# A change to a kernel

A Trainium2 kernel in Tile for eight cores. Each change is traced through the code before it is run; then its result is given, and at the end why.

## The inputs

From the reference program:

~~~python
D_MODEL = 1024
BATCH = 1
SEQ = 2048
DEPTH = 2
GRID_W = 64
CTX_LEN = 256
EPS = 1e-6
POOL_GROUPS = 4
POOL_WINDOWS = (2, 4, 8, 16)
POOL_WIDTH = D_MODEL // 4
POOL_GROUP_DIM = POOL_WIDTH // POOL_GROUPS
HEAD_DIM = 128
N_Q_HEADS = (D_MODEL - POOL_WIDTH) // HEAD_DIM
N_KV_HEADS = 2
ATT_WIDTH = N_Q_HEADS * HEAD_DIM
KV_WIDTH = N_KV_HEADS * HEAD_DIM
Q_BLOCK = 128
ROPE_THETA = 10000.0
ROPE_FREQS = HEAD_DIM // 4
EVEN_SPLITS = (POOL_WIDTH, 2 * POOL_WIDTH, 2 * POOL_WIDTH + ATT_WIDTH,
               2 * POOL_WIDTH + ATT_WIDTH + KV_WIDTH, 2 * POOL_WIDTH + ATT_WIDTH + 2 * KV_WIDTH)
EVEN_IN = 2 * POOL_WIDTH + 2 * ATT_WIDTH + 2 * KV_WIDTH
EVEN_MIX = POOL_WIDTH + ATT_WIDTH
HY_ORDER = 2
HY_WIDTH = 3 * D_MODEL // 4
HY_EMB = 33
HY_BANDS = (HY_EMB - 1) // 2
HY_HIDDEN = 64
HY_DECAY_TARGET = 1e-2
HY_FAST_DECAY = 0.3
HY_SLOW_DECAY = 1.5
FN_WIDTH = D_MODEL - HY_WIDTH
ODD_IN = (HY_ORDER + 2) * HY_WIDTH + 2 * FN_WIDTH
ODD_MIX = HY_WIDTH + FN_WIDTH
~~~

The reference program's inputs, by name, type and shape, before any split over the cores:

~~~text
x: bfloat16 [1, 2048, 1024]
c: bfloat16 [1, 1024]
ctx: bfloat16 [1, 256, 1024]
c_ctx: bfloat16 [1024]
w_mod: bfloat16 [2, 1024, 3072]
b_mod: bfloat16 [2, 3072]
norm_g: bfloat16 [2, 1024]
ev_w_in: bfloat16 [1, 1024, 2560]
ev_w_out: bfloat16 [1, 1024, 1024]
pool_w: bfloat16 [1, 4, 64, 64]
pool_scale: bfloat16 [1, 256]
q_norm_g: bfloat16 [1, 128]
k_norm_g: bfloat16 [1, 128]
od_w_in: bfloat16 [1, 1024, 3584]
od_w_out: bfloat16 [1, 1024, 1024]
hy_conv_w: bfloat16 [1, 3, 2304]
hy_conv_b: bfloat16 [1, 2304]
hy_w1: bfloat16 [1, 33, 64]
hy_b1: bfloat16 [1, 64]
hy_w2: bfloat16 [1, 64, 64]
hy_b2: bfloat16 [1, 64]
hy_w3: bfloat16 [1, 64, 3072]
hy_freq: bfloat16 [1, 64]
hy_skip: bfloat16 [1, 2, 768]
fn_w: bfloat16 [1, 256, 256]
final_g: bfloat16 [1024]
~~~

## The kernel

This version passes the check below. Parts that the changes do not touch are left out, as marked.

~~~python
import math
import numpy as np
import ml_dtypes
import concourse.bass as bass
import concourse.tile as tile
from concourse import mybir
BF = mybir.dt.bfloat16
FH = mybir.dt.float16
F32 = mybir.dt.float32
ALU = mybir.AluOpType
ACTF = mybir.ActivationFunctionType
AX = mybir.AxisListType
RG = [list(range(8))]
ALLAX = ("core_a", "core_b", "hbm")
NBF = ml_dtypes.bfloat16
DBG = None
def input_shard_spec():
    return {
        "x": (None, ALLAX, None),
        "ctx": (None, ALLAX, None),
        "w_mod": (None, None, ALLAX),
        "b_mod": (None, ALLAX),
    }
def _rope_consts():
    inv = 10000.0 ** (-np.arange(32, dtype=np.float64) / 32)
    t = np.arange(2048)
    row, col = t // 64, t % 64
    ang = np.stack([row[:, None] * inv, col[:, None] * inv], 1)
    cos = np.repeat(np.cos(ang)[:, :, None, :], 2, 2).reshape(2048, 128)
    sin = np.repeat(np.sin(ang)[:, :, None, :], 2, 2).reshape(2048, 128)
    cs = np.zeros((8, 128, 2, 288), np.float32)
    for r in range(8):
        cs[r, :, 0, :256] = cos[r * 256:(r + 1) * 256].T
        cs[r, :, 1, :256] = sin[r * 256:(r + 1) * 256].T
        cs[r, :, 0, 256:] = 1.0
    rot = np.zeros((128, 128), np.float32)
    for a in range(2):
        for f in range(32):
            i0, i1 = a * 64 + f, a * 64 + 32 + f
            rot[i1, i0] = -1.0
            rot[i0, i1] = 1.0
    return cs, rot
def _pool_consts():
    b = np.zeros((8, 128, 4, 3, 256), np.float32)
    for r in range(8):
        for g, w in enumerate((2, 4, 8, 16)):
            for j in range(256):
                t = r * 256 + j
                lo, hi = max(0, t - w // 2), min(2048, t + w // 2)
                c = 1.0 / (hi - lo)
                for s in range(lo, hi):
                    l = s - r * 256
                    v = c - (1.0 if s == t else 0.0)
                    if 0 <= l < 256:
                        b[r, l % 128, g, l // 128, j] += v
                    else:
                        rr, off = s // 256, s % 256
                        e = off if off < 8 else 8 + (off - 248)
                        b[r, rr * 16 + e, g, 2, j] += v
    return b.reshape(8, 128, 4 * 3 * 256)
def _edge_sel():
    s = np.zeros((8, 8, 4), np.float32)
    m = np.ones((8, 128, 2), np.float32)
    for r in range(8):
        if r > 0:
            s[r, r - 1, 0] = 1.0
        else:
            m[r, :, 0] = 0.0
        if r < 7:
            s[r, r + 1, 3] = 1.0
        else:
            m[r, :, 1] = 0.0
    return s, m
def _fft_consts():
    a16 = np.arange(16)
    a32 = np.arange(32)
    def stage_a(na):
        a = np.arange(na)
        w = np.zeros((na, 32))
        for r in range(32):
            f1 = r if r <= 16 else r - 16
            ph = 2 * np.pi * a * f1 / 32
            w[:, r] = np.cos(ph) if r <= 16 else -np.sin(ph)
        return w
    fa16 = np.zeros((8, 16, 8, 32))
# ... lines 86 to 99 left out
    for r in range(32):
        f1 = r if r <= 16 else r - 16
        ph = 2 * np.pi * a16 * f1 / 32
        if r == 0 or r == 16:
            v = np.cos(ph)
        elif r < 16:
            v = 2 * np.cos(ph)
        else:
            v = -2 * np.sin(ph)
        for c in range(4):
            wi[c, r, c, :] = v / 4096
    ga = np.zeros((16, 16))
    for r in range(16):
        f1 = r if r <= 8 else r - 8
        ph = 2 * np.pi * a16 * f1 / 16
        ga[:, r] = np.cos(ph) if r <= 8 else -np.sin(ph)
    fg = np.zeros((8, 16, 8, 16))
    for c in range(8):
        fg[c, :, c, :] = ga
    gb = np.zeros((128, 16, 3, 128))
    for f1 in range(16):
        th = 2 * np.pi * ((b[:, None] * (f1 + 16 * f2[None, :])) % 2048) / 2048
        gb[:, f1, 0] = np.cos(th)
        gb[:, f1, 1] = -np.sin(th)
        gb[:, f1, 2] = np.sin(th) if f1 <= 8 else -np.cos(th)
    return (fa16.reshape(128, 256), fa32.reshape(128, 128), fb.reshape(128, -1), ib.reshape(128, -1),
            wi.reshape(128, 64), fg.reshape(128, 128), gb.reshape(128, -1))
def _filter_consts():
    L = 2048
# ... lines 129 to 148 left out
def _fn_cs():
    k = np.arange(256)
    th = 2 * np.pi * (np.outer(k, k) % 256) / 256
    n = 1.0 / math.sqrt(2048.0 * 256.0)
    return np.stack([np.cos(th) * n, np.sin(th) * n], 1).reshape(256, 512)
def kernel(tc, ins, outs):
    nc = tc.nc
    dbg = DBG
    def inl(name, arr, dt=NBF):
        return nc.inline_tensor(np.ascontiguousarray(np.asarray(arr).astype(dt)), name=name)
    pid = nc.partition_id()
    cs_np, rot_np = _rope_consts()
    fa16, fa32, fb, ib, wi, fg, gb = _fft_consts()
# ... lines 162 to 176 left out
    evn = [0]
    from contextlib import ExitStack
    with ExitStack() as st:
        st.enter_context(nc.allow_low_precision("bf16 intermediates"))
        st.enter_context(nc.allow_non_contiguous_dma(reason="small parameter loads"))
        cp = st.enter_context(tc.sbuf_pool(name="const", bufs=1))
        wk = st.enter_context(tc.sbuf_pool(name="work", bufs=2))
        dp = st.enter_context(tc.tile_pool(name="dram", bufs=1, space=bass.MemoryType.DRAM))
        pp = st.enter_context(tc.psum_pool(name="psum", bufs=1))
        def ps(shape, dt=F32, tag="s", name="ps"):
            bufs = {"s": 5, "t": 2, "o": 1}[tag]
            return pp.tile(shape, dt, tag=tag, name=name, bufs=bufs)
        def T(shape, dt=BF, name="t", tag=None, pool=None, **kw):
            return (pool or cp).tile(shape, dt, name=name, tag=tag or name, **kw)
        def RING(shape, name, dt=BF):
            return cp.tile(shape, dt, name=name, tag="ring", bufs=4)
        def BIG(shape, name, dt=BF):
            return cp.tile(shape, dt, name=name, tag="big6", bufs=4)
        def evac(out_ap, in_ap):
            evn[0] += 1
            if evn[0] % 2:
                nc.scalar.copy(out_ap, in_ap)
            else:
                nc.vector.tensor_copy(out_ap, in_ap)
        def dump(name, ap):
            if dbg is not None and name in dbg:
                shape = list(ap.shape)
                d = nc.dram_tensor("dbg_" + name, shape, ap.dtype)
                nc.sync.dma_start(out=d[tuple(slice(None) for _ in shape)], in_=ap)
        man = ExitStack()
        man.enter_context(tc.manual_schedule(engines={mybir.EngineType.PE, mybir.EngineType.Activation, mybir.EngineType.DVE, mybir.EngineType.Pool, mybir.EngineType.SP}))
        sync = nc.sync
        cc_raw = T([128, 2, 8], name="cc_raw")
        bm = T([1, 2, 384], name="bm")
        nc.scalar.dma_start(out=cc_raw[:, 0, :], in_=ins["c"][0, :].rearrange("(p k) -> p k", k=8))
        nc.scalar.dma_start(out=cc_raw[:, 1, :], in_=ins["c_ctx"][:].rearrange("(p k) -> p k", k=8))
        wm = RING([128, 2, 8, 384], "wm")
        sync.dma_start(out=wm[:, 0, :, :], in_=ins["w_mod"][0, :, :].rearrange("(p k) n -> p k n", k=8))
        sync.dma_start(out=bm[:], in_=ins["b_mod"][:, :].unsqueeze(0))
        emb = wk.tile([33, 2, 2, 256], BF, name="emb", tag="sqj")
        sync.dma_start(out=emb[:].rearrange("p a b c -> p (a b c)"), in_=d_emb[bass.ds(pid, 1), :, :].rearrange("o p f -> (o p) f"))
        w1s = T([33, 64], name="w1s")
        w2s = T([128, 64], name="w2s")
# ... lines 220 to 232 left out
        for a, nm in enumerate(("hy_freq", "hy_b1", "hy_b2")):
            for i in range(2):
                nc.gpsimd.dma_start(out=rows[92 + a:93 + a, 64 * i:64 * (i + 1)], in_=ins[nm][0:1, :])
        sync.dma_start(out=rows[16:70, :], in_=ins["hy_conv_w"][0, :, :].rearrange("t (j p) -> (t j) p", p=128))
        sync.dma_start(out=rows[70:88, :], in_=ins["hy_conv_b"][0, :].rearrange("(j p) -> j p", p=128))
        sync.dma_start(out=rows[88:90, :], in_=ins["pool_scale"][0, :].rearrange("(j p) -> j p", p=128))
        FA16, FA32, WI, FG, ID, rot = sm[:, 0:256], sm[:, 256:384], sm[:, 384:448], sm[:, 448:576], sm[:, 576:704], sm[:, 704:832]
        w0v = ins["ev_w_in"][0, :, :].rearrange("(k p) n -> p k n", p=128)
        Wkv = RING([128, 8, 768], "Wkv")
        sync.dma_start(out=Wkv[:, :, 0:256], in_=w0v[:, :, 1280:1536])
        ones_b = T([128, 128], name="ones_b")
# ... lines 244 to 251 left out
        def rpow(out_ap, ss_ap, inv_n, post=1.0):
            p, n = ss_ap.shape
            tmp = wk.tile([128, 16], F32, name="rpt")
            nc.vector.tensor_scalar(tmp[:p, :n], ss_ap, inv_n / (post * post), 1e-6 / (post * post), op0=ALU.mult, op1=ALU.add)
            nc.gpsimd.tensor_tensor(out_ap, tmp[:p, :n], nhalf[:p, :n], op=ALU.pow)
        cth = wk.tile([128, 2, 8], F32, name="cth")
        nc.scalar.activation(cth[:], cc_raw[:], ACTF.Tanh, scale=0.5)
        cth2 = wk.tile([128, 2, 8], F32, name="cth2")
        nc.vector.tensor_scalar(cth2[:], cth[:], 0.5, 0.5, op0=ALU.mult, op1=ALU.add)
        cc = T([128, 8, 2], name="cc")
        nc.vector.tensor_tensor(cc[:].rearrange("p k s -> p s k"), cth2[:], cc_raw[:], op=ALU.mult)
        modp = T([128, 2, 2, 8, 2], F32, name="modp")
        gateb = T([128, 2, 1024], FH, name="gateb")
        m_alls = [None, None]
        def modulate_mm(l):
            m_loc = T([2, 384], FH, name="m_loc%d" % l)
            pm = ps([2, 384], tag="t")
            for k in range(8):
                nc.tensor.matmul(pm[:], cc[:, k, :], wm[:, l, k, :], start=(k == 0), stop=False)
            nc.tensor.matmul(pm[:], ones_b[0:1, 0:2], bm[0:1, l, :], start=False, stop=True)
            nc.vector.tensor_copy(m_loc[:], pm[:])
            return m_loc
        def modulate_x(l, m_loc):
            m_all = T([2, 8, 384], FH, name="m_all%d" % l, tag=("bigB", "hkT")[l])
            m_alls[l] = m_all
            with tc.collective(replica_groups=RG, shared_outs=[m_all[:]], sems=1) as c_:
                inc = c_.remote_dma_broadcast_einops(m_all[:], m_loc[:], remote_sem=c_.sems[0], repeat="R p f -> S p R f")
                c_.wait_inc(c_.sems[0], inc, acquire=[m_all[:]])
        def mrow(l, t):
            n0 = t * 128
            return m_alls[l][0:2, n0 // 384, n0 % 384:n0 % 384 + 128]
        def modparams(l):
            pm = ps([128, 16, 2], tag="t")
            for t in range(16):
                nc.tensor.matmul(pm[:, t, :], mrow(l, t), IDH[0:2, 0:2], start=True, stop=True)
            nc.vector.tensor_copy(modp[:, l, 0, :, :], pm[:, 0:8, :])
            sc1 = wk.tile([128, 8, 2], F32, name="sc1")
            nc.vector.tensor_scalar(sc1[:], pm[:, 8:16, :], 1.0, None, op0=ALU.add)
            nc.vector.tensor_tensor(modp[:, l, 1, :, :], sc1[:], prm[:, l * 8:(l + 1) * 8].unsqueeze(2).to_broadcast([128, 8, 2]), op=ALU.mult)
        def gates(l):
            for hh in range(2):
                pm = ps([128, 512], tag="t")
                for t in range(4):
                    nc.tensor.matmul(pm[:, t * 128:(t + 1) * 128], selg[:], mrow(l, 16 + hh * 4 + t), start=True, stop=True)
                nc.scalar.copy(gateb[:, l, hh * 512:(hh + 1) * 512], pm[:])
        m_loc0 = modulate_mm(0)
        sq_junk = wk.tile([128, 1024], BF, name="sqj", tag="sqj")
        for q in range(2):
            nc.scalar.activation(sq_junk[:], xt[:, q, :], ACTF.Square, accum_out=ss[:, q:q + 1])
        nc.scalar.activation(sq_junk[0:32, :], cxt[:], ACTF.Square, accum_out=ss[0:32, 2:3])
        rs = T([128, 4], F32, name="rs")
        rpow(rs[:, 0:3], ss[:, 0:3], 1.0 / 1024)
        modulate_x(0, m_loc0)
        nc.gpsimd.memset(Wkv[0:1, 0, 256:257], 0.0)
        sync.dma_start(out=Wkv[:, :, 256:512], in_=w0v[:, :, 1536:1792])
        sync.dma_start(out=Wkv[:, :, 512:768], in_=w0v[:, :, 0:256])
        cs = T([128, 2, 288], F32, name="cs", tag="cs")
        sync.dma_start(out=cs[:], in_=d_cs[bass.ds(pid, 1), :, :].rearrange("o p (a t) -> p (o a) t", a=2))
        w3s = T([128, 2, 96], name="w3s")
        sk0 = T([1, 2, 96], name="sk0")
        for o in range(2):
            for h in range(2):
                for i in range(2):
                    c0 = (o * 2 + i) * 768
                    sync.dma_start(out=w3s[64 * i:64 * (i + 1), o, h * 48:(h + 1) * 48].rearrange("p (j c) -> p j c", c=8),
                                   in_=ins["hy_w3"][0, :, c0:c0 + 768].rearrange("p (j s) -> p j s", s=128)[:, :, bass.ds(pid * 8 + h * 64, 8)])
                sync.dma_start(out=sk0[:, o, h * 48:(h + 1) * 48].rearrange("p (j c) -> p j c", c=8),
                               in_=ins["hy_skip"][0, o:o + 1, :].rearrange("p (j s) -> p j s", s=128)[:, :, bass.ds(pid * 8 + h * 64, 8)])
        Wq = RING([128, 8, 768], "Wq")
        sync.dma_start(out=Wq[:], in_=w0v[:, :, 512:1280])
        Wb = RING([128, 8, 768], "Wb")
        sync.dma_start(out=Wb[:], in_=w0v[:, :, 1792:2560])
        IDH = T([128, 128], FH, name="IDH")
        nc.vector.tensor_copy(IDH[:], ID)
        IDF = T([128, 128], F32, name="IDF")
        nc.vector.tensor_copy(IDF[:], ID)
        prm = T([128, 95], F32, name="prm")
        pp_ = ps([128, 95], BF, tag="o")
        nc.tensor.transpose(pp_[:], rows[:], ID[0:95, 0:95])
        nc.vector.tensor_copy(prm[:], pp_[:])
# ... lines 332 to 336 left out
        def u_h2a():
            fpf_ = fpf
            nc.vector.tensor_scalar(fpf_[:, 0:1], prm[:, 92:93], 1.0 / (2 * math.pi), None, op0=ALU.mult)
            nc.vector.tensor_scalar(fpf_[:, 1:3], prm[:, 93:95], fpf_[:, 0:1], None, op0=ALU.mult)
            p1 = ps([128, 256], tag="t")
            for i in range(2):
                for hl in range(2):
                    nc.tensor.matmul(p1[64 * i:64 * (i + 1), :], w1s[:], emb[:, i, hl, :], start=(hl == 0), stop=(hl == 1))
            sin_layer(h1f[:], p1[:], 1)
            nc.vector.tensor_copy(h1h[:], h1f[:])
            nc.vector.tensor_tensor(h1l[:], h1f[:], h1h[:], op=ALU.subtract)
        def u_h2b():
            p2 = ps([128, 256], tag="t")
            for i in range(2):
                sl = slice(64 * i, 64 * (i + 1))
                nc.tensor.matmul(p2[sl, :], w2s[sl, :], h1h[sl, :], start=True, stop=False)
                nc.tensor.matmul(p2[sl, :], w2s[sl, :], h1l[sl, :], start=False, stop=True)
            sin_layer(h2l[:], p2[:], 2)
        fpf = T([128, 4], F32, name="fpf")
        MAGIC = 12582912.0
        def sin_layer(out_t, pmm, bcol):
            u = wk.tile([128, 256], F32, name="fu", tag="sth")
            nc.vector.tensor_scalar(u[:], pmm, fpf[:, 0:1], fpf[:, bcol:bcol + 1], op0=ALU.mult, op1=ALU.add)
            r = wk.tile([128, 256], F32, name="fr", tag="tg")
            nc.vector.tensor_scalar(r[:], u[:], MAGIC, None, op0=ALU.add)
            nc.vector.scalar_tensor_tensor(u[:], r[:], MAGIC, u[:], op0=ALU.subtract, op1=ALU.subtract)
            nc.scalar.activation(out_t, u[:], ACTF.Sin, scale=-6.2831850)
        h1f = wk.tile([128, 256], F32, name="h1f", tag="tg")
        h1h = T([128, 256], name="h1h")
# ... lines 366 to 371 left out
        decay = fbuf[0:96, 2048:6144].rearrange("p (a n) -> p a n", a=2)
        with tc.collective(replica_groups=RG, shared_outs=[h2a], sems=1) as c_:
            inc = c_.remote_dma_broadcast_einops(h2a, h2l[:], remote_sem=c_.sems[0], repeat="R p f -> S p R f")
            c_.wait_inc(c_.sems[0], inc, acquire=[h2a])
        hT = T([128, 8, 288], FH, name="hT", tag="hT")
        pts = []
# ... lines 378 to 401 left out
        KV = T([128, 1088], FH, name="KV", tag="KV")
# ... lines 403 to 407 left out
        for h in range(2):
# ... lines 409 to 412 left out
            kb = wk.tile([128, 288], FH, name="qb", tag="qb")
            nc.scalar.copy(kb[:], pk[:])
            sq = wk.tile([128, 288], BF, name="qsq", tag="qsq")
# ... lines 416 to 418 left out
        def vproj(t, c0, n, out_ap, eng):
            m = 128 if t < 2 else 32
            pv = ps([128, 256], tag="t")
            for k in range(8):
                nc.tensor.matmul(pv[0:m, :], hT[:, k, t * 128:t * 128 + m], Wkv[:, k, c0:c0 + 256], start=(k == 0), stop=(k == 7))
            if eng:
                nc.vector.tensor_copy(out_ap, pv[0:m, :])
            else:
                nc.scalar.copy(out_ap, pv[0:m, :])
        vproj(0, 256, 256, KV[:, 576:832], 0)
        for h in range(2):
# ... lines 430 to 434 left out
            t1 = wk.tile([128, 288], F32, name="qt1", tag="qt1")
            nc.vector.tensor_tensor(t1[:], pks[h][:], Ct[:, 1, :], op=ALU.mult)
            t2 = wk.tile([128, 288], F32, name="qt2", tag="qt2")
# ... lines 438 to 446 left out
        ed_in = dp.tile([48, 256], FH, name="ed_in")
        ed_out = dp.tile([8, 48, 256], FH, name="ed_out")
# ... lines 449 to 465 left out
        with tc.collective(replica_groups=RG, shared_outs=[KVa[:], edv], sems=2) as c_:
            i1 = c_.remote_dma_broadcast_einops(KVa[:], KV[:], remote_sem=c_.sems[0], repeat="R p f -> S p R f")
            i2 = c_.remote_dma_broadcast_einops(edv, ed_in[:, :].rearrange("a b -> (a b)"), remote_sem=c_.sems[1], repeat="R c -> S (R c)")
            c_.wait_inc(c_.sems[0], i1, acquire=[KVa[:]])
            c_.wait_inc(c_.sems[1], i2, acquire=[edv])
        nc.gpsimd.memset(wm[0:1, 1, 0, 0:1], 0.0)
        sync.dma_start(out=wm[:, 1, :, :], in_=ins["w_mod"][1, :, :].rearrange("(p k) n -> p k n", k=8))
        qT = T([128, 6, 256], FH, name="qT", tag="qT")
        qss = ps([128, 16], tag="o")
        pend = None
        def q_rest(h, pk, kb, sq):
            pr = ps([128, 256])
            nc.tensor.matmul(pr[:], rotg[:, 0, :], kb[:, 0:256], start=True, stop=True)
            for t in range(2):
                nc.tensor.matmul(qss[:, h * 2 + t:h * 2 + t + 1], sq[:, t * 128:(t + 1) * 128], ones_b[:, 0:1], start=True, stop=True)
            t1 = wk.tile([128, 288], F32, name="qt1", tag="qt1")
            nc.vector.tensor_tensor(t1[:, 0:256], pk[:], Ct[:, 0, 0:256], op=ALU.mult)
            t2 = wk.tile([128, 288], F32, name="qt2", tag="qt2")
            nc.vector.tensor_tensor(t2[:, 0:256], pr[:], cs[:, 1, 0:256], op=ALU.mult)
            nc.vector.tensor_tensor(qT[:, h, :], t1[:, 0:256], t2[:, 0:256], op=ALU.add)
        for h in range(6):
# ... lines 487 to 489 left out
            kb = wk.tile([128, 288], FH, name="qb", tag="qb")
            nc.scalar.copy(kb[:, 0:256], pk[:])
            sq = wk.tile([128, 288], BF, name="qsq", tag="qsq")
# ... lines 493 to 505 left out
        CV = T([128, 2, 256], FH, name="CV")
# ... lines 507 to 519 left out
        def silu2(out_ap, in_ps, n, tag):
            th = wk.tile([128, 512], F32, name="sth", tag="sth")
            nc.scalar.activation(th[:, 0:n], in_ps, ACTF.Tanh, scale=0.5)
            nc.vector.scalar_tensor_tensor(out_ap, th[:, 0:n], 1.0, in_ps, op0=ALU.add, op1=ALU.mult)
        def kslice(h, b):
            if b < 4:
                return [(i * 256, KVa[:, 2 * b + i, h * 288:h * 288 + 256]) for i in range(2)]
            return [(0, KVa[:, :, h * 288 + 256:h * 288 + 288])]
        def vtile(h, kt):
            if kt < 16:
                return KVa[:, kt // 2, 576 + (kt % 2) * 256 + h * 128:576 + (kt % 2) * 256 + (h + 1) * 128]
            return CV[:, kt - 16, h * 128:(h + 1) * 128]
        bg = T([128, 2, 768], name="bg", tag="bg")
# ... lines 533 to 536 left out
        def silu_pair(out_ap, pv_ap, n):
            th = wk.tile([128, 512], F32, name="sth", tag="sth")
            nc.scalar.activation(th[:, 0:n], pv_ap, ACTF.Tanh, scale=0.5)
            yield
            nc.vector.scalar_tensor_tensor(out_ap, th[:, 0:n], 1.0, pv_ap, op0=ALU.add, op1=ALU.mult)
        def u_bg(t, c0, c1, tag="t"):
            pv = ps([128, 512], tag=tag)
            for k in range(8):
                nc.tensor.matmul(pv[:, 0:c1 - c0], hT[:, k, t * 128:(t + 1) * 128], Wb[:, k, c0:c1], start=(k == 0), stop=(k == 7))
            yield
            yield from silu_pair(bg[:, t, c0:c1], pv[:, 0:c1 - c0], c1 - c0)
        def u_ag(g):
            pv = ps([128, 256], tag="t")
            for k in range(8):
                nc.tensor.matmul(pv[:], wap[:, k * 256 + g * 128:k * 256 + (g + 1) * 128], hT[:, k, 0:256], start=(k == 0), stop=(k == 7))
            yield
            yield from silu_pair(ag[:, g, :], pv[:], 256)
        def u_pool(cg):
# ... lines 555 to 561 left out
            dT = wk.tile([128, 256], FH, name="dT", tag="qb")
# ... lines 563 to 566 left out
            nc.vector.scalar_tensor_tensor(yT[:, cg, :], py[:], psc[:, cg:cg + 1], ag[:, cg, :], op0=ALU.mult, op1=ALU.mult)
        def u_gate(l, hh):
            pm = ps([128, 512], tag="t")
            for t in range(4):
                nc.tensor.matmul(pm[:, t * 128:(t + 1) * 128], selg[:], mrow(l, 16 + hh * 4 + t), start=True, stop=True)
            yield
            nc.scalar.activation(gateb[:, l, hh * 512:(hh + 1) * 512], pm[:], ACTF.Copy, scale=0.5)
        def u_modp(l):
            yield
            yield
            modparams(l)
        def drain(g):
            for _ in g:
                pass
# ... lines 581 to 591 left out
        FB = T([128, 17, 3, 128], name="FB")
# ... lines 593 to 595 left out
        for hh in range(2):
            w_ = RING([128, 8, 512], "wo0")
            sync.dma_start(out=w_[:], in_=wov[:, :, hh * 512:(hh + 1) * 512])
            wo0.append(w_)
        w1v = ins["od_w_in"][0, :, :].rearrange("(k p) n -> p k n", p=128)
        W1 = {}
        def ldw1(nm, c0, c1):
            W1[nm] = RING([128, 8, c1 - c0], "W1" + nm)
            nc.sync.dma_start(out=W1[nm][:], in_=w1v[:, :, c0:c1])
        ldw1("v", 0, 768)
        ldw1("f", 3072, 3584)
        M = ps([128, 512], tag="o")
        def att_mm(h, q, b):
            sb = ps([128, 512]) if b < 4 else M[:, 0:256]
            for (o, kap) in kslice(h // 3, b):
                nc.tensor.matmul(sb[:, o:o + 256], qT[:, h, q * 128:(q + 1) * 128], kap, start=True, stop=True)
            return sb
        class Step:
            pass
        def att_max(s_, b):
            n = 512 if b < 4 else 256
            nc.vector.reduce_max(s_.mx5[:, b:b + 1], s_.S[b][:, 0:n], axis=AX.X)
        def att_bias(s_):
            mx = wk.tile([128, 2], F32, name="mx")
            hq = s_.h * 2 + s_.q
            nc.vector.reduce_max(mx[:, 0:1], s_.mx5[:, 0:5], axis=AX.X)
            nc.vector.tensor_scalar(mx[:, 1:2], mx[:, 0:1], nrq[:, hq:hq + 1], None, op0=ALU.mult)
            s_.mx = mx
        def att_exp(s_, b0, b1):
            hq = s_.h * 2 + s_.q
            if b0 == 0:
                s_.P = BIG([128, 2304], "P", FH)
                s_.l5 = wk.tile([128, 8], F32, name="l5")
            for b in range(b0, b1):
                n = 512 if b < 4 else 256
                nc.scalar.activation(s_.P[:, b * 512:b * 512 + n], s_.S[b][:, 0:n], ACTF.Exp, bias=s_.mx[:, 1:2], scale=rq[:, hq:hq + 1], accum_out=s_.l5[:, b:b + 1])
        def new_step(h, q):
            s_ = Step()
            s_.h, s_.q, s_.S = h, q, []
            s_.mx5 = wk.tile([128, 8], F32, name="mx5")
            return s_
        def att_T(s_, g3):
            if g3 == 0:
                s_.PT = BIG([128, 18, 128], "PT", FH)
            pt = ps([128, 6, 128], FH, tag="t")
            for i in range(6):
                kt = g3 * 6 + i
                nc.tensor.transpose(pt[:, i, :], s_.P[:, kt * 128:(kt + 1) * 128], IDH[:])
            return pt
        def att_pv(s_):
            po = M[:, 256:384]
            for kt in range(18):
                nc.tensor.matmul(po, s_.PT[:, kt, :], vtile(s_.h // 3, kt), start=(kt == 0), stop=(kt == 17))
            s_.po = po
        def att_norm(s_):
            li = wk.tile([128, 2], F32, name="li")
            nc.vector.reduce_sum(li[:, 0:1], s_.l5[:, 0:5], axis=AX.X)
            nc.vector.reciprocal(li[:, 1:2], li[:, 0:1])
            s_.yb = wk.tile([128, 128], FH, name="yb")
            nc.vector.scalar_tensor_tensor(s_.yb[:], s_.po, li[:, 1:2], bg[:, s_.q, s_.h * 128:(s_.h + 1) * 128], op0=ALU.mult, op1=ALU.mult)
        def att_yT(s_):
            pt = ps([128, 128], FH, tag="t")
            nc.tensor.transpose(pt[:], s_.yb[:], IDH[:])
            nc.vector.tensor_scalar(yT[:, 2 + s_.h, s_.q * 128:(s_.q + 1) * 128], pt[:], 0.5, None, op0=ALU.mult)
        x1 = T([128, 2, 1024], F32, name="x1")
        def u_wo(q, hh, n2):
            c0 = hh * 512 + n2 * 256
            pw_ = ps([128, 256], tag="t")
            for k in range(8):
                nc.tensor.matmul(pw_[:], yT[:, k, q * 128:(q + 1) * 128], wo0[hh][:, k, n2 * 256:(n2 + 1) * 256], start=(k == 0), stop=(k == 7))
            yield
            yield
            tg = wk.tile([128, 512], F32, name="tg", tag="tg")
            nc.vector.tensor_tensor(tg[:, 0:256], pw_[:], gateb[:, 0, c0:c0 + 256], op=ALU.mult)
            nc.gpsimd.tensor_tensor(x1[:, q, c0:c0 + 256], tg[:, 0:256], xt[:, q, c0:c0 + 256], op=ALU.add)
        steps = [(h, q) for q in range(2) for h in range(6)]
        fill = {1: [u_ag(0)], 2: [u_ag(1)], 3: [u_pool(0)], 4: [u_pool(1)], 5: [u_modp(1)], 6: [u_gate(1, 0)], 7: [u_gate(1, 1)],
# ... lines 673 to 682 left out
        for i_ in range(len(steps)):
            fl = fill.get(i_, [])
            def phase():
                for f in fl:
                    next(f, None)
            def smm(b):
                if nxt:
                    nxt.S.append(att_mm(nxt.h, nxt.q, b))
            def smax(b):
                if nxt:
                    att_max(nxt, b)
# ... lines 694 to 711 left out
            smm(4)
            nn = new_step(*steps[i_ + 2]) if i_ + 2 < len(steps) else None
            if nn:
                nn.S.append(att_mm(nn.h, nn.q, 0))
# ... lines 716 to 731 left out
        man = st.enter_context(ExitStack())
        man.enter_context(tc.manual_schedule(engines={mybir.EngineType.SP}))
        for hh in range(2):
            for n2 in range(2):
                drain(u_wo(1, hh, n2))
        dump("x1", x1[:])
        ldw1("g", 2304, 3072)
        ldw1("x1", 768, 1536)
        fcs = T([128, 2, 512], name="fcs", tag="cxt")
        nc.sync.dma_start(out=fcs[:], in_=d_fcs[:, :].rearrange("(k p) n -> p k n", p=128))
        fw = T([128, 2, 256], name="fw", tag="uF")
        nc.sync.dma_start(out=fw[:], in_=ins["fn_w"][0, :, :].rearrange("(k p) n -> p k n", p=128))
        FM = T([128, 2, 512], name="FM")
# ... lines 745 to 751 left out
        for q in range(2):
            sqj = wk.tile([128, 1024], BF, name="sqj", tag="sqj")
            nc.scalar.activation(sqj[:], x1[:, q, :], ACTF.Square, accum_out=ss1[:, q:q + 1])
        rs1 = T([128, 2], F32, name="rs1")
        rpow(rs1[:], ss1[:], 1.0 / 1024)
        xn1 = T([128, 2, 1024], FH, name="xn1", tag="yT")
        for q in range(2):
            nc.vector.tensor_scalar(xn1[:, q, :], x1[:, q, :], rs1[:, q:q + 1], None, op0=ALU.mult)
        Ee = T([8, 2, 1024], FH, name="Ee", tag="xt")
        with tc.collective(replica_groups=RG, shared_outs=[Ee[:]], sems=1) as c_:
            i1 = c_.remote_dma_broadcast_einops(Ee[:, 0, :], xn1[0:1, 0, :], remote_sem=c_.sems[0], repeat="R p d -> S (R p) d")
            i2 = c_.remote_dma_broadcast_einops(Ee[:, 1, :], xn1[127:128, 1, :], remote_sem=c_.sems[0], repeat="R p d -> S (R p) d")
            c_.wait_inc(c_.sems[0], i1 + i2, acquire=[Ee[:]])
        hT1 = T([128, 8, 258], FH, name="hT1", tag="hT")
        for k2 in range(4):
# ... lines 767 to 771 left out
            for kk in range(2):
                k = k2 * 2 + kk
                if kk == 0:
                    nc.scalar.activation(hT1[:, k, 1:257], pt[:, kk, :], ACTF.Identity, bias=modp[:, 1, 0, k, 0:1], scale=modp[:, 1, 1, k, 0:1])
                else:
                    nc.vector.tensor_scalar(hT1[:, k, 1:257], pt[:, kk, :], modp[:, 1, 1, k, 0:1], modp[:, 1, 0, k, 0:1], op0=ALU.mult, op1=ALU.add)
        pe = ps([128, 8, 2])
        for k in range(8):
            nc.tensor.matmul(pe[:, k, :], Ee[:, 1, k * 128:(k + 1) * 128], selt[:, 0:2], start=True, stop=False)
            nc.tensor.matmul(pe[:, k, :], Ee[:, 0, k * 128:(k + 1) * 128], selt[:, 2:4], start=False, stop=True)
        e1 = wk.tile([128, 8, 2], F32, name="e1")
        nc.vector.tensor_tensor(e1[:], pe[:], modp[:, 1, 1, :, 0:1].to_broadcast([128, 8, 2]), op=ALU.mult)
        e2 = wk.tile([128, 8, 2], F32, name="e2")
        nc.vector.tensor_tensor(e2[:], e1[:], modp[:, 1, 0, :, 0:1].to_broadcast([128, 8, 2]), op=ALU.add)
        nc.vector.tensor_tensor(hT1[:, :, 0:258:257], e2[:], mskt[:].unsqueeze(1).to_broadcast([128, 8, 2]), op=ALU.mult)
        psk = ps([96, 2], tag="o")
# ... lines 788 to 791 left out
        hkd = [dp.tile([96, 4096], BF, name="hkd%d" % o) for o in range(2)]
        nrm = T([96, 2, 4], F32, name="nrm")
        for o in range(2):
            hk = [BIG([96, 2048], "hk") for i in range(2)]
            for i in range(2):
                for ch in range(4):
# ... lines 798 to 800 left out
                hj = wk.tile([96, 1024], BF, name="hj", tag="sqj")
                for c2 in range(2):
                    nc.scalar.activation(hj[:], hk[i][:, c2 * 1024:(c2 + 1) * 1024], ACTF.Abs, accum_out=nrm[:, o, i * 2 + c2:i * 2 + c2 + 1])
            nr = wk.tile([96, 4], F32, name="nr")
            nc.vector.reduce_sum(nr[:, 0:1], nrm[:, o, :], axis=AX.X)
            nc.vector.tensor_scalar(nr[:, 1:2], nr[:, 0:1], 1e-6, None, op0=ALU.add)
            nc.vector.reciprocal(nr[:, 2:3], nr[:, 1:2])
            k0 = wk.tile([96, 1], F32, name="k0")
            nc.vector.scalar_tensor_tensor(k0[:], hk[0][:, 0:1], nr[:, 2:3], skt[:, o:o + 1], op0=ALU.mult, op1=ALU.add)
            for i in range(2):
                nc.vector.tensor_scalar(hk[i][:], hk[i][:], nr[:, 2:3], None, op0=ALU.mult)
            nc.vector.tensor_copy(hk[0][:, 0:1], k0[:])
            nc.vector.memset(hk[1][:, 0:1], 0.0)
            for i in range(2):
                nc.gpsimd.dma_start(out=hkd[o][:, i * 2048:(i + 1) * 2048], in_=hk[i][:])
        def proj(nm, col, lo, hi):
            p_ = ps([128, 258])
            for k in range(8):
                nc.tensor.matmul(p_[:, 0:hi - lo], W1[nm][:, k, col:col + 128], hT1[:, k, lo:hi], start=(k == 0), stop=(k == 7))
            return p_
        gt = T([128, 8, 256], name="gt", tag="xt")
        Fd = dp.tile([64, 2048], BF, name="Fd")
        def a2a(src, nj, dst):
            dview = dst[:, :].rearrange("(j i) t -> j i t", i=16)
            with tc.collective(replica_groups=RG, shared_outs=[dview], sems=1) as c_:
                i1 = c_.remote_dma_broadcast_einops(dview, src, remote_sem=c_.sems[0], rearrange="R (S i) j t -> S j i (R t)", sizes={"S": 8, "i": 16, "R": 8})
                c_.wait_inc(c_.sems[0], i1, acquire=[dview])
        def conv_group(g):
            U = T([128, 6, 256], name="U%d" % g, tag=("qT", "bg", "qT")[g])
            for j in range(6):
                p_ = proj(("v", "x1", "x2")[g], j * 128, 0, 258)
                jj = g * 6 + j
                t1 = wk.tile([128, 256], F32, name="cv1", tag="qt1")
                nc.scalar.activation(t1[:], p_[:, 1:257], ACTF.Identity, bias=prm[:, 70 + jj:71 + jj], scale=prm[:, 34 + jj:35 + jj])
                t2 = wk.tile([128, 256], F32, name="cv2", tag="qt2")
                nc.vector.scalar_tensor_tensor(t2[:], p_[:, 0:256], prm[:, 16 + jj:17 + jj], t1[:], op0=ALU.mult, op1=ALU.add)
                nc.vector.scalar_tensor_tensor(U[:, j, :], p_[:, 2:258], prm[:, 52 + jj:53 + jj], t2[:], op0=ALU.mult, op1=ALU.add)
            D = dp.tile([96, 2048], BF, name="D%d" % g)
            dview = D[:, :].rearrange("(h j c) t -> h j c t", h=2, c=8)
            with tc.collective(replica_groups=RG, shared_outs=[dview], sems=1) as c_:
                i1 = sum(c_.remote_dma_broadcast_einops(dview[h], U[h * 64:(h + 1) * 64], remote_sem=c_.sems[0], rearrange="R (S c) j t -> S j c (R t)") for h in range(2))
                c_.wait_inc(c_.sems[0], i1, acquire=[dview])
            Z = T([128, 12, 128], name="Z%d" % g, tag=("cs", "Ct", "kk_t")[g])
            nc.gpsimd.dma_start(out=Z[:], in_=D[:, :].rearrange("(q c) (a b) -> (c a) q b", c=8, b=128))
            return Z
        def gproj(js):
            for j in js:
                p_ = proj("g", j * 128, 1, 257)
                silu2(gt[:, j, :], p_[:, 0:256], 256, "g1")
# ... lines 850 to 854 left out
        PQ = T([128, 4, 256], name="PQ", tag="KV")
# ... lines 856 to 865 left out
        for o in range(2):
            hkT = T([128, 24, 128], name="hkT", tag="hkT")
            nc.gpsimd.dma_start(out=hkT[:], in_=hkd[o][:, :].rearrange("(q c) (a b) -> (c a) q b", c=4, b=128))
            Yk = BIG([128, 32, 96], "Yk")
            for g4 in range(6):
                py = ps([128, 4, 4, 32], tag="t")
# ... lines 872 to 882 left out
        GB = RING([128, 16, 3, 128], "GB")
        nc.sync.dma_start(out=GB[:].rearrange("p a b c -> p (a b c)"), in_=d_gb[:, :])
        Zx1 = conv_group(1)
        ldw1("x2", 1536, 2304)
        IB = RING([128, 17, 3, 128], "IB")
        nc.sync.dma_start(out=IB[:].rearrange("p a b c -> p (a b c)"), in_=d_ib[:, :])
        Zx2 = conv_group(2)
        dump("Zv", Zv[:])
        dump("Zx2", Zx2[:])
        wo1 = []
        for hh in range(2):
            w_ = RING([128, 8, 512], "wo1")
            nc.sync.dma_start(out=w_[:], in_=ins["od_w_out"][0, :, :].rearrange("(k p) n -> p k n", p=128)[:, :, hh * 512:(hh + 1) * 512])
            wo1.append(w_)
        Fin = T([128, 8, 128], name="Fin", tag="cxt")
        nc.gpsimd.dma_start(out=Fin[:], in_=Fd[:, :].rearrange("(q c) (a b) -> (c a) q b", c=8, b=128))
        man.close()
        man = st.enter_context(ExitStack())
        man.enter_context(tc.manual_schedule(engines={mybir.EngineType.PE, mybir.EngineType.Activation, mybir.EngineType.DVE, mybir.EngineType.Pool, mybir.EngineType.SP}))
        YF = BIG([128, 16, 64], "YF")
        OF = BIG([32, 128, 16], "OF")
        yr = T([128, 8, 256], name="yr", tag="hT")
        yT1 = T([128, 8, 256], name="yT1", tag="yT")
        cw = T([128, 8, 2, 2, 96], name="cw", tag="hkT")
        def four_a(g4):
            py = ps([128, 4, 8, 16])
            for i in range(4):
                nc.tensor.matmul(py[:, i, :, :].rearrange("p c r -> p (c r)"), Fin[:, g4 * 4 + i, :], FG, start=True, stop=True)
            nc.vector.tensor_copy(YF[:, :, g4 * 32:(g4 + 1) * 32].rearrange("p r c -> p c r"), py[:].rearrange("p q c r -> p (q c) r"))
        def four_b(f4):
            po_ = ps([32, 4, 128])
            for fi in range(4):
                f1 = f4 * 4 + fi
                rr = f1 if f1 <= 8 else 16 - f1
                has_im = 1 <= rr <= 7
                ri = 8 + rr
                terms = [(YF[:, rr, 0:32], 0)]
                if has_im:
                    terms.append((YF[:, ri, 0:32], 2 if f1 <= 8 else 1))
                terms.append((YF[:, rr, 32:64], 1))
                if has_im:
                    terms.append((YF[:, ri, 32:64], 0 if f1 <= 8 else 2))
                for n_, (lh, m_) in enumerate(terms):
                    nc.tensor.matmul(po_[:, fi, :], lh, GB[:, f1, m_, :], start=(n_ == 0), stop=(n_ == len(terms) - 1))
            nc.scalar.copy(OF[:, :, f4 * 4:(f4 + 1) * 4].rearrange("p b f -> p f b"), po_[:])
        def conv_a(Y, z, g2):
            py = ps([128, 2, 8, 32])
            for i in range(2):
                nc.tensor.matmul(py[:, i, :, :].rearrange("p c r -> p (c r)"), z[:, g2 * 2 + i, :], FA16, start=True, stop=True)
            (nc.vector.tensor_copy, nc.scalar.copy)[g2 % 2](Y[:, :, g2 * 16:(g2 + 1) * 16].rearrange("p r c -> p c r"), py[:].rearrange("p q c r -> p (q c) r"))
        pairs = [[f for f in (2 * i, 2 * i + 1) if f < 17] for i in range(9)]
        def conv_b(Y, i):
            fs = pairs[i]
            pz = ps([128, 2, 2, 96])
            for n_, f1 in enumerate(fs):
                dftb(nc, pz[:, n_, :, :], Y, FB, f1)
            zb = cw[:, i % 4]
            nc.scalar.copy(zb[:, 0:len(fs)], pz[:, 0:len(fs)])
            return zb
        def conv_pw(o, i, zb):
            fs = pairs[i]
            nf = len(fs)
            Ko = Kf[:, fs[0]:fs[0] + nf, :, o * 96:(o + 1) * 96]
            A = wk.tile([128, 2, 2, 96], BF, name="pA", tag="qsq")
            nc.vector.tensor_tensor(A[:, 0:nf], zb[:, 0:nf, 0:1, :].to_broadcast([128, nf, 2, 96]), Ko, op=ALU.mult)
            B = wk.tile([128, 2, 2, 96], BF, name="pB", tag="qt1")
            nc.vector.tensor_tensor(B[:, 0:nf], zb[:, 0:nf, 1:2, :].to_broadcast([128, nf, 2, 96]), Ko, op=ALU.mult)
            Pp = cw[:, 4 + i % 4]
            nc.vector.tensor_tensor(Pp[:, 0:nf, 0, :], A[:, 0:nf, 0, :], B[:, 0:nf, 1, :], op=ALU.subtract)
            nc.vector.tensor_tensor(Pp[:, 0:nf, 1, :], A[:, 0:nf, 1, :], B[:, 0:nf, 0, :], op=ALU.add)
            return Pp
        def conv_c(Pp, i):
            fs = pairs[i]
            pu = ps([128, 2, 2, 96])
            for n_, f1 in enumerate(fs):
                nc.tensor.matmul(pu[:, n_, 0, :], IB[:, f1, 0, :], Pp[:, n_, 0, :], start=True, stop=False)
                nc.tensor.matmul(pu[:, n_, 0, :], IB[:, f1, 2, :], Pp[:, n_, 1, :], start=False, stop=True)
                if 1 <= f1 <= 15:
                    nc.tensor.matmul(pu[:, n_, 1, :], IB[:, f1, 0, :], Pp[:, n_, 1, :], start=True, stop=False)
                    nc.tensor.matmul(pu[:, n_, 1, :], IB[:, f1, 1, :], Pp[:, n_, 0, :], start=False, stop=True)
            return pu
        def conv_u(U, pu, i):
            fs = pairs[i]
            f0, nf = fs[0], len(fs)
            if 1 <= i <= 7:
                nc.scalar.copy(U[:].rearrange("p c (h r) -> p r h c", h=2)[:, f0:f0 + nf], pu[:, 0:nf])
            else:
                nc.scalar.copy(U[:, :, f0:f0 + nf].rearrange("p c r -> p r c"), pu[:, 0:nf, 0, :])
                if i == 0:
                    nc.scalar.copy(U[:, :, 17], pu[:, 1, 1, :])
        four = [lambda f4=f4: four_b(f4) for f4 in range(4)]
        for g2 in range(6):
            if g2 == 0:
                Y = BIG([128, 32, 96], "Y")
            conv_a(Y, Zv, g2)
        four_a(0)
        four_a(1)
        zn1 = T([128, 12, 128], name="zn1", tag="cs")
        for o in range(2):
            U = BIG([128, 96, 32], "Uu")
            zbs = {0: conv_b(Y, 0), 1: conv_b(Y, 1)}
            pus = {}
            for i in range(9):
                Pp = conv_pw(o, i, zbs[i])
                if i + 2 < 9:
                    zbs[i + 2] = conv_b(Y, i + 2)
                pus[i] = conv_c(Pp, i)
                if i:
                    conv_u(U, pus[i - 1], i - 1)
            conv_u(U, pus[8], 8)
            UT = BIG([128, 24, 128], "UT")
            for g8 in range(3):
                pt = ps([128, 8, 128], BF, tag="t")
                for i in range(8):
                    q = g8 * 8 + i
                    nc.tensor.transpose(pt[:, i, :], U[:, q * 4:(q + 1) * 4, :].rearrange("p c r -> p (c r)"), ID)
                (nc.vector.tensor_copy, nc.scalar.copy)[g8 % 2](UT[:, g8 * 8:(g8 + 1) * 8, :], pt[:])
            Xg = Zx1 if o == 0 else Zx2
            zn = BIG([128, 12, 128], "zn") if o == 0 else zn1
            for g3 in range(3):
                if o == 0:
                    four.pop(0)()
                pz = ps([128, 4, 128])
                for hh in range(2):
                    nc.tensor.matmul(pz[hh * 64:(hh + 1) * 64, :, :].rearrange("p a b -> p (a b)"), WI, UT[:, g3 * 8 + hh:g3 * 8 + 8:2, :], start=True, stop=True)
                nc.vector.tensor_tensor(zn[:, g3 * 4:(g3 + 1) * 4, :], pz[:], Xg[:, g3 * 4:(g3 + 1) * 4, :], op=ALU.mult)
            if o == 0:
                Y = BIG([128, 32, 96], "Y")
                for g2 in range(6):
                    conv_a(Y, zn, g2)
                    if g2 == 0:
                        four.pop(0)()
                rvf = yr[:, 6:8, :]
                with tc.collective(replica_groups=RG, shared_outs=[rvf], sems=1) as c_:
                    i1 = c_.remote_dma_broadcast_einops(rvf, OF[:].rearrange("p a b -> p (a b)"), remote_sem=c_.sems[0], rearrange="R (j i) (S t) -> S (R i) j t", sizes={"S": 8, "i": 16, "R": 8})
                    c_.wait_inc(c_.sems[0], i1, acquire=[rvf])
        rvh = yr[:, 0:6, :]
        with tc.collective(replica_groups=RG, shared_outs=[rvh], sems=1) as c_:
            i1 = 0
            for h in range(2):
                for a in range(2):
                    i1 += c_.remote_dma_broadcast_einops(yr[h * 64:(h + 1) * 64, 0:6, a * 128:(a + 1) * 128], zn1[a:128:2, h * 6:(h + 1) * 6, :], remote_sem=c_.sems[0], rearrange="R (c S) j b -> S (R c) j b", sizes={"S": 8, "R": 8})
            c_.wait_inc(c_.sems[0], i1, acquire=[rvh])
        dump("zn1", zn1[:])
        nc.vector.tensor_tensor(yT1[:, 6:8, :], yr[:, 6:8, :], gt[:, 6:8, :], op=ALU.mult)
        for q in range(2):
            nc.vector.tensor_tensor(yT1[:, 0:6, q * 128:(q + 1) * 128], yr[:, 0:6, q * 128:(q + 1) * 128], gt[:, 0:6, q * 128:(q + 1) * 128], op=ALU.mult)
        dump("yT1", yT1[:])
        man.close()
        man = st.enter_context(ExitStack())
        man.enter_context(tc.manual_schedule(engines={mybir.EngineType.SP}))
        fgr = T([1, 1024], name="fgr", tag="cxn")
        nc.sync.dma_start(out=fgr[:], in_=ins["final_g"][:].unsqueeze(0))
        fgb = T([128, 1024], name="fgb", tag="cxt")
        for hh in range(2):
            pf = ps([128, 512])
            nc.tensor.matmul(pf[:], ones_b[0:1, :], fgr[0:1, hh * 512:(hh + 1) * 512], start=True, stop=True)
            evac(fgb[:, hh * 512:(hh + 1) * 512], pf[:])
        ss2 = T([128, 2], F32, name="ss2")
        rs2 = T([128, 2], F32, name="rs2")
        for q in range(2):
            x2 = BIG([128, 1024], "x2", F32)
            fin = BIG([128, 1024], "fin")
            for hh in range(2):
                pw_ = ps([128, 512])
                for k in range(8):
                    nc.tensor.matmul(pw_[:], yT1[:, k, q * 128:(q + 1) * 128], wo1[hh][:, k, :], start=(k == 0), stop=(k == 7))
                tg = wk.tile([128, 512], F32, name="tg", tag="tg")
                nc.vector.tensor_tensor(tg[:], pw_[:], gateb[:, 1, hh * 512:(hh + 1) * 512], op=ALU.mult)
                nc.vector.tensor_tensor(x2[:, hh * 512:(hh + 1) * 512], tg[:], x1[:, q, hh * 512:(hh + 1) * 512], op=ALU.add)
            sqj = wk.tile([128, 1024], BF, name="sqj", tag="sqj")
            nc.scalar.activation(sqj[:], x2[:], ACTF.Square, accum_out=ss2[:, q:q + 1])
            rpow(rs2[:, q:q + 1], ss2[:, q:q + 1], 1.0 / 1024)
            nc.vector.scalar_tensor_tensor(fin[:], x2[:], rs2[:, q:q + 1], fgb[:], op0=ALU.mult, op1=ALU.mult)
            fall = T([128, 8, 1024], name="fall", tag="bigB")
            with tc.collective(replica_groups=RG, shared_outs=[fall[:]], sems=1) as c_:
                i1 = c_.remote_dma_broadcast_einops(fall[:], fin[:], remote_sem=c_.sems[0], repeat="R p d -> S p R d")
                c_.wait_inc(c_.sems[0], i1, acquire=[fall[:]])
            nc.sync.dma_start(out=out[0, :, :].rearrange("(r q p) d -> p r q d", p=128, q=2)[:, :, q, :], in_=fall[:])
def dftb(nc, pz, Y, FB, f1):
    has_im = 1 <= f1 <= 15
    nc.tensor.matmul(pz[:, 0, :], FB[:, f1, 0, :], Y[:, f1, :], start=True, stop=not has_im)
    if has_im:
        nc.tensor.matmul(pz[:, 0, :], FB[:, f1, 1, :], Y[:, 16 + f1, :], start=False, stop=True)
        nc.tensor.matmul(pz[:, 1, :], FB[:, f1, 0, :], Y[:, 16 + f1, :], start=True, stop=False)
    nc.tensor.matmul(pz[:, 1, :], FB[:, f1, 2, :], Y[:, f1, :], start=not has_im, stop=True)
~~~

## The check

Each version is built for the chip and then run in the instruction-level simulator with its race detector on. The run must end, and the outputs must be finite and agree with the reference within bounds. A version can fail by a data race, a semaphore race, a deadlock, NaN or inf, wrong values, a read of memory that it has not written, or a refusal by the build. The simulator fills memory that was never written with NaN and refuses most reads of bytes that still belong to an earlier tile. Tile gives a tile its slot at its first write; tiles of one tag take their slots in the order in which the code first writes them, while other ready work may be reordered; a deadlock over slots is found when the kernel is built.

## Change 1, to the kernel above

~~~diff
--- before.py
+++ after.py
@@ -4,6 +4,8 @@
 import concourse.bass as bass
 import concourse.tile as tile
 from concourse import mybir
+from concourse.libnrt import PhysicalAddress
+from concourse.replica_groups import get_dma_mask_from_physical, logical_to_physical_core_id
 BF = mybir.dt.bfloat16
 FH = mybir.dt.float16
 F32 = mybir.dt.float32
@@ -1056,8 +1058,15 @@
             nc.vector.scalar_tensor_tensor(fin[:], x2[:], rs2[:, q:q + 1], fgb[:], op0=ALU.mult, op1=ALU.mult)
             fall = T([128, 8, 1024], name="fall", tag="bigB")
             with tc.collective(replica_groups=RG, shared_outs=[fall[:]], sems=1) as c_:
-                i1 = c_.remote_dma_broadcast_einops(fall[:], fin[:], remote_sem=c_.sems[0], repeat="R p d -> S p R d")
-                c_.wait_inc(c_.sems[0], i1, acquire=[fall[:]])
+                for arm in tc.SwitchCoreId([mybir.EngineType.Pool]):
+                    rank, first, total = arm.logical % 8, arm.logical - arm.logical % 8, 0
+                    home = PhysicalAddress.from_phys(logical_to_physical_core_id(first, arm.node_id_4), node_id=arm.node_id_4)
+                    c_.remote_dma(fall[:, rank, :], fin[:], remote_sem=c_.sems[0], pid=home.pnc, routing_id=home.rid, dma_engine_mask=get_dma_mask_from_physical(arm.pa.phys, home.phys))
+                    if rank == 0:
+                        for r in range(8):
+                            src = logical_to_physical_core_id(first + r, arm.node_id_4)
+                            total += bin(get_dma_mask_from_physical(src, home.phys)).count("1")
+                        c_.wait_inc(c_.sems[0], total, acquire=[fall[:]])
             nc.sync.dma_start(out=out[0, :, :].rearrange("(r q p) d -> p r q d", p=128, q=2)[:, :, q, :], in_=fall[:])
 def dftb(nc, pz, Y, FB, f1):
     has_im = 1 <= f1 <= 15
~~~

### Trace

1. The diff, in order.
   - Hunk 1 imports `PhysicalAddress`, `get_dma_mask_from_physical` and `logical_to_physical_core_id`. It touches no memory.
   - Hunk 2a removes the broadcast `remote_dma_broadcast_einops(fall[:], fin[:], ..., repeat="R p d -> S p R d")` and the unconditional `c_.wait_inc(c_.sems[0], i1, acquire=[fall[:]])`.
   - Hunk 2b adds a per-core switch on Pool. Each arm sends `fin[:]` into `fall[:, rank, :]` on one core, `home`. An arm with `rank == 0` also counts mask bits and waits on `c_.sems[0]`.
   - Unchanged after it: `nc.sync.dma_start(out=out[0, ...][:, :, q, :], in_=fall[:])`. Buffers involved are `fall` (tag `bigB`), `fin` (tag `big6`) and one semaphore per trip of `q`.

2. Shapes and bytes. `fin` is [128, 1024] bf16, 2048 bytes per partition. `fall` is [128, 8, 1024] bf16, 16384 bytes per partition. `fall[:, rank, :]` is [128, 1024] at byte offset `rank * 2048`: rank 0 covers 0 to 2047, rank 3 covers 6144 to 8191, rank 7 covers 14336 to 16383. Dim 0 is the 128 partitions and the last dim is contiguous. The eight slices are disjoint and fill the tile on the core that receives them. Dtypes agree, so no cast occurs. The tile shapes and pool tags are the same as before, so no space grows.

3. Which core receives? `first = arm.logical - arm.logical % 8`. With `RG = [list(range(8))]`, logical 0 gives rank 0 and first 0; logical 3 gives rank 3 and first 0; logical 7 gives rank 7 and first 0. `home` is therefore the physical address of logical core 0 in every arm that one of these eight cores takes. Eight writes of 2048 bytes per partition leave eight cores, and all land in core 0's `fall`. The old line had `repeat="R p d -> S p R d"`: each sender R reached every destination S, so each of the eight cores got all eight slices.

4. Is the count on core 0 consistent with what arrives? For r = 0, 3 and 7 the loop takes `src = logical_to_physical_core_id(first + r, arm.node_id_4)` and adds the set bits of `get_dma_mask_from_physical(src, home.phys)`. The sender passes the mask of `arm.pa.phys` to `home.phys`, which is the same pair if `arm.pa.phys` is that core's physical id. The Trainium skill says that a DMA spread over k engines has its semaphore filled by increments tied to those engines, and that only the full count means the data has landed. Whether a masked remote send raises its remote semaphore by one per mask bit is set inside `remote_dma`, whose body is not printed. This count stays open and carries no verdict.

5. Can the semaphore on core 0 be met by a different set of increments? All eight increments belong to one `c_.sems[0]` and the wait asks for their sum, so if the unit is right, no proper subset reaches `total`. For q = 0 and q = 1 two separate `tc.collective` blocks open. On other cores no core's send arrives at that semaphore in this block, and the kernel's own lines place no wait there. A wait that hangs on cores 1 to 7 is therefore not in the printed lines: `c_.wait_inc` sits under `if rank == 0:`.

6. Could q = 1 overwrite core 0's `fall` while its q = 0 output DMA still reads? `T(..., tag="bigB")` comes from `cp`, opened with `bufs=1`, so both `fall` tiles use one slot. The second block declares `shared_outs=[fall[:]]`, and the collective's own ready signalling must hold remote senders until core 0 has released the old tile. The same declaration covers the peers for the targeted send, provided those signals do not depend on the transfer form. The printed lines show no violation, though they do not show the signalling either.

7. What about the source `fin`? It is written by the DVE `scalar_tensor_tensor` before the block and read by `remote_dma` in each arm. `BIG` has four slots; the trip at q = 0 takes `x2` and `fin`, and so does the trip at q = 1, making four tiles. No further `BIG` tile follows, so no slot holding `fin` is rewritten after these sends.

8. Who writes `fall` on cores 1 to 7 before the store reads it? Core 0: slices 0 to 7 arrive, the wait for `total` passes, and the store reads 16384 written bytes per partition. Core 3: its arm issues one send from its `fin`, with destination `home`, which is core 0. No arm on any core names core 3 as destination. Core 3 then falls out of the switch and reaches `nc.sync.dma_start(..., in_=fall[:])`. That line is outside both `if rank == 0:` and the switch, so core 3 reads all of its own `fall`. Core 7 does the same. Even the slice that core 3 computed, `fall[:, 3, :]`, is absent from its local tile, because the send goes to core 0.

9. What do those bytes contain? The `bigB` tag first served `m_all0`, `T([2, 8, 384], FH, ..., tag=("bigB", "hkT")[l])`, which has 8 * 384 * 2 = 6144 bytes on two partitions only. Other holders may be in left-out lines, but none of them writes under the name `fall`. After the slot passes to `fall` at q = 0, on cores 1 to 7 the bytes are either never written or an earlier tile's. At q = 1 nothing on those cores has written them either.

10. Does declaring the tile a shared output close this? `shared_outs=[fall[:]]` and `acquire=[fall[:]]` describe ownership and order; neither moves data. The arm holding the acquire is taken on core 0 alone. Tile's tracking can make SP wait behind the switch, but on core 3 waiting behind an arm that sends elsewhere does not fill the local tile. The question ends in a read with no producer on seven cores.

11. Would it matter if only core 0's output were compared? Core 0's rows are complete. The read on cores 1 to 7 still executes in the simulator, and a read of bytes belonging to an earlier tile is refused when it occurs, before any comparison. If all cores' outputs are compared, NaN or stale values would appear as well.

12. Weighing. The shapes, slices and `fin` lifetime hold up. The mask-bit count, the builder's handling of a wait in one arm, and the ready signals rest on unprinted code. The missing producer of `fall` on cores 1 to 7 is independent of schedule and occurs at the first trip, q = 0. A refused read of unwritten or stale tile bytes is the likeliest first failure; NaN in the output ranks behind it, and a builder refusal or semaphore fault behind that.

Verdict before the run: it reads memory that it has not written, or goes out of bounds (chance of passing: 10 in 100).

### Result

The version read memory that it had not written, or went out of bounds.

~~~text
concourse.bass_interp.WorkerFailure: Worker process crashed during simulation: 2 (exit code 1), 4 (exit code 1), 5 (exit code 1), 7 (exit code 1)
Worker 2 raised RuntimeError: Attempt to read data for sbuf tensor fall_3452 (id: 371) accessed memory that's potentially conflicting with
- KVa_462 (line 192, id: 70)
(The other workers' errors are in this exception's `raised`, and on stderr.)
~~~

## Why change 1 failed

Another version passed the same check. Against the failing version:

~~~diff
--- before.py
+++ after.py
@@ -972,6 +972,10 @@
                 nc.scalar.copy(U[:, :, f0:f0 + nf].rearrange("p c r -> p r c"), pu[:, 0:nf, 0, :])
                 if i == 0:
                     nc.scalar.copy(U[:, :, 17], pu[:, 1, 1, :])
+        fall0 = T([128, 8, 1024], name="fall0", tag="bigB")
+        fall1a = RING([128, 6, 1024], "fall1a")
+        nc.gpsimd.memset(fall0[:], 0.0)
+        nc.gpsimd.memset(fall1a[:], 0.0)
         four = [lambda f4=f4: four_b(f4) for f4 in range(4)]
         for g2 in range(6):
             if g2 == 0:
@@ -1014,6 +1018,8 @@
                     conv_a(Y, zn, g2)
                     if g2 == 0:
                         four.pop(0)()
+                fall1b = BIG([128, 2, 1024], "fall1b")
+                nc.gpsimd.memset(fall1b[:], 0.0)
                 rvf = yr[:, 6:8, :]
                 with tc.collective(replica_groups=RG, shared_outs=[rvf], sems=1) as c_:
                     i1 = c_.remote_dma_broadcast_einops(rvf, OF[:].rearrange("p a b -> p (a b)"), remote_sem=c_.sems[0], rearrange="R (j i) (S t) -> S (R i) j t", sizes={"S": 8, "i": 16, "R": 8})
@@ -1042,32 +1048,39 @@
             evac(fgb[:, hh * 512:(hh + 1) * 512], pf[:])
         ss2 = T([128, 2], F32, name="ss2")
         rs2 = T([128, 2], F32, name="rs2")
-        for q in range(2):
-            x2 = BIG([128, 1024], "x2", F32)
-            fin = BIG([128, 1024], "fin")
-            for hh in range(2):
-                pw_ = ps([128, 512])
-                for k in range(8):
-                    nc.tensor.matmul(pw_[:], yT1[:, k, q * 128:(q + 1) * 128], wo1[hh][:, k, :], start=(k == 0), stop=(k == 7))
-                tg = wk.tile([128, 512], F32, name="tg", tag="tg")
-                nc.vector.tensor_tensor(tg[:], pw_[:], gateb[:, 1, hh * 512:(hh + 1) * 512], op=ALU.mult)
-                nc.vector.tensor_tensor(x2[:, hh * 512:(hh + 1) * 512], tg[:], x1[:, q, hh * 512:(hh + 1) * 512], op=ALU.add)
-            sqj = wk.tile([128, 1024], BF, name="sqj", tag="sqj")
-            nc.scalar.activation(sqj[:], x2[:], ACTF.Square, accum_out=ss2[:, q:q + 1])
-            rpow(rs2[:, q:q + 1], ss2[:, q:q + 1], 1.0 / 1024)
-            nc.vector.scalar_tensor_tensor(fin[:], x2[:], rs2[:, q:q + 1], fgb[:], op0=ALU.mult, op1=ALU.mult)
-            fall = T([128, 8, 1024], name="fall", tag="bigB")
-            with tc.collective(replica_groups=RG, shared_outs=[fall[:]], sems=1) as c_:
+        every = [fall0[:], fall1a[:], fall1b[:]]
+        with tc.collective(replica_groups=RG, shared_outs=every, sems=2) as c_:
+            for q in range(2):
+                x2 = BIG([128, 1024], "x2", F32)
+                fin = T([128, 1024], name="fin%d" % q, tag=("qT", "bg")[q])
+                for hh in range(2):
+                    pw_ = ps([128, 512])
+                    for k in range(8):
+                        nc.tensor.matmul(pw_[:], yT1[:, k, q * 128:(q + 1) * 128], wo1[hh][:, k, :], start=(k == 0), stop=(k == 7))
+                    tg = wk.tile([128, 512], F32, name="tg", tag="tg")
+                    nc.vector.tensor_tensor(tg[:], pw_[:], gateb[:, 1, hh * 512:(hh + 1) * 512], op=ALU.mult)
+                    nc.vector.tensor_tensor(x2[:, hh * 512:(hh + 1) * 512], tg[:], x1[:, q, hh * 512:(hh + 1) * 512], op=ALU.add)
+                sqj = wk.tile([128, 1024], BF, name="sqj", tag="sqj")
+                nc.scalar.activation(sqj[:], x2[:], ACTF.Square, accum_out=ss2[:, q:q + 1])
+                rpow(rs2[:, q:q + 1], ss2[:, q:q + 1], 1.0 / 1024)
+                nc.vector.scalar_tensor_tensor(fin[:], x2[:], rs2[:, q:q + 1], fgb[:], op0=ALU.mult, op1=ALU.mult)
+                falls = [fall0[:]] if q == 0 else [fall1a[:], fall1b[:]]
+                slot = [fall0[:, r, :] if q == 0 else fall1a[:, r, :] if r < 6 else fall1b[:, r - 6, :] for r in range(8)]
                 for arm in tc.SwitchCoreId([mybir.EngineType.Pool]):
                     rank, first, total = arm.logical % 8, arm.logical - arm.logical % 8, 0
                     home = PhysicalAddress.from_phys(logical_to_physical_core_id(first, arm.node_id_4), node_id=arm.node_id_4)
-                    c_.remote_dma(fall[:, rank, :], fin[:], remote_sem=c_.sems[0], pid=home.pnc, routing_id=home.rid, dma_engine_mask=get_dma_mask_from_physical(arm.pa.phys, home.phys))
+                    c_.remote_dma(slot[rank], fin[:], remote_sem=c_.sems[q], pid=home.pnc, routing_id=home.rid, dma_engine_mask=get_dma_mask_from_physical(arm.pa.phys, home.phys))
                     if rank == 0:
                         for r in range(8):
                             src = logical_to_physical_core_id(first + r, arm.node_id_4)
                             total += bin(get_dma_mask_from_physical(src, home.phys)).count("1")
-                        c_.wait_inc(c_.sems[0], total, acquire=[fall[:]])
-            nc.sync.dma_start(out=out[0, :, :].rearrange("(r q p) d -> p r q d", p=128, q=2)[:, :, q, :], in_=fall[:])
+                        c_.wait_inc(c_.sems[q], total, acquire=falls)
+                ov = out[0, :, :].rearrange("(r q p) d -> p r q d", p=128, q=2)
+                r0 = 0
+                for fl_ in falls:
+                    n_ = fl_.shape[1]
+                    nc.sync.dma_start(out=ov[:, r0:r0 + n_, q, :], in_=fl_)
+                    r0 += n_
 def dftb(nc, pz, Y, FB, f1):
     has_im = 1 <= f1 <= 15
     nc.tensor.matmul(pz[:, 0, :], FB[:, f1, 0, :], Y[:, f1, :], start=True, stop=not has_im)
~~~

The change replaces a broadcast that filled `fall` on all eight cores. Each arm now makes one push, `c_.remote_dma(fall[:, rank, :], ...)`, to `home`, which is logical core 0 for these eight cores. So core 0 receives eight slices and cores 1 to 7 receive none. The store with `in_=fall[:]` stands outside the switch and runs on every core. The acquire sits under `if rank == 0:`, and `c_.wait_inc` only declares a coming count: it moves no data. On core 1 the store reads a tile without a writer, over bytes still belonging to `KVa`. The deciding rule, from the message and the check, is that such a read is refused. Likely this is trip q = 0; the message names no trip.

In the passing kernel, the broadcast wrote all of `fall` on each core. The repair's `memset` of `fall0`, `fall1a` and `fall1b` gives every core a local writer, ordered before the collective. It supplies zeros, not the result: cores 1 to 7 still store zeros. The pass shows that these do not spoil the comparison, so the memsets mainly satisfy the check. On a chip, cores 1 to 7 would store stale bytes where the repair stores zeros. The missing writer leaves core 0's own slices alone, so to this fault likely only the checker objects (not run on a chip).

The trace in hindsight. Step 8 decided it, with step 10 closing the escape through `shared_outs`. The message settles step 9's alternative for worker 2: the bytes belonged to an earlier tile, `KVa`, whose declaration is left out. It bears out step 11: the refusal came at the read, before any comparison. The passing version keeps the mask-bit count of step 4 and the wait in one arm, so in the simulator neither fails. The ready signals of step 6 rested on unprinted code; the repair no longer reuses one slot for both trips, so that doubt stays open. Step 12's "first trip, q = 0" is likely, not shown.

To carry over. When an all-core broadcast becomes a send to one core, check every later read of the destination that still runs on all cores: each core needs its own writer of those bytes, and a declared acquire is not one.
